# A change to a kernel

A Trainium2 kernel in raw Bass. Each change is traced through the code before it is run; then its result is given, and at the end why.

## The inputs

From the reference program:

~~~python
D_MODEL = 1024
BATCH = 1
SEQ = 1024
DEPTH = 1
D_MIX = D_MODEL
S5_WIDTH = D_MIX // 2
S5_GROUP = 16
S5_GROUPS = S5_WIDTH // S5_GROUP
S5_STATE = 64
S5_MAX_RE = -1e-4
DN_HEADS = 4
DN_HEAD_DIM = 128
DN_WIDTH = DN_HEADS * DN_HEAD_DIM
DN_CONV = 5
DN_CHUNK = 64
IN_COLS = S5_WIDTH + 4 * DN_WIDTH + 4 * DN_HEADS
N_EXPERT_GROUPS = 4
EXPERTS_PER_GROUP = 8
N_EXPERTS = N_EXPERT_GROUPS * EXPERTS_PER_GROUP
TOP_K = 2
D_EXPERT = 512
MOE_BLOCK = 128
NORM_EPS = 1e-6
kernel_name = 'hybrid_s5_gdn_hier_moe_encoder'
~~~

The reference program's inputs, by name, type and shape:

~~~text
x: float32 [1, 1024, 1024]
norm_mix: float32 [1, 1024]
w_in: float32 [1, 1024, 2576]
s5_lam_re: float32 [1, 2, 32, 64]
s5_lam_im: float32 [1, 2, 32, 64]
s5_log_dt: float32 [1, 2, 32]
s5_b_re: float32 [1, 2, 32, 64, 16]
s5_b_im: float32 [1, 2, 32, 64, 16]
s5_c_re: float32 [1, 2, 32, 16, 64]
s5_c_im: float32 [1, 2, 32, 16, 64]
s5_d: float32 [1, 512]
s5_w_glu: float32 [1, 512, 512]
s5_b_glu: float32 [1, 512]
gdn_conv_w: float32 [1, 5, 1536]
gdn_a_log: float32 [1, 2, 4]
gdn_dt_bias: float32 [1, 2, 4]
gdn_norm_w: float32 [1, 128]
w_out: float32 [1, 1024, 1024]
norm_ffn: float32 [1, 1024]
router_w_group: float32 [1, 1024, 4]
router_b_group: float32 [1, 4]
router_w_expert: float32 [1, 4, 1024, 8]
router_b_expert: float32 [1, 4, 8]
expert_w_gate: float32 [1, 32, 1024, 512]
expert_w_up: float32 [1, 32, 1024, 512]
expert_w_down: float32 [1, 32, 512, 1024]
norm_final: float32 [1024]
~~~

## The kernel

This version passes the check below. Parts that the changes do not touch are left out, as marked.

~~~python
from contextlib import ExitStack, contextmanager
import math
import concourse.bass as bass
from concourse import mybir
F32 = mybir.dt.float32
F32R = mybir.dt.float32r
I32 = mybir.dt.int32
U32 = mybir.dt.uint32
ALU = mybir.AluOpType
ACT = mybir.ActivationFunctionType
AX = mybir.AxisListType
P = 128
D = 1024
L = 1024
KT = D // P
TT = L // P
H = 4
# ... lines 18 to 21 left out
GC = 16
NS = 64
T5 = 8
NC5 = L // T5
# ... lines 26 to 32 left out
MAXB = L * 2 // P + NEXP - 1
# ... lines 34 to 36 left out
class Steps:
    def __init__(self, eng, sem):
        self.eng, self.sem, self.n = eng, sem, 0
    def __call__(self, ins):
        self.n += 1
        ins.then_inc(self.sem, 1)
        return self.n
    def done(self, n=None):
        self.eng.wait_ge(self.sem, self.n if n is None else n)
# ... lines 46 to 60 left out
def constants(core):
    c = {}
    c["ident"] = core.sb("ident", [P, P])
# ... lines 64 to 66 left out
def make_constants(pool, c, made):
    step = Steps(pool, made)
# ... lines 69 to 71 left out
    step(pool.affine_select(out=c["ident"][:], in_=one, compare_op=ALU.is_equal, fill=0.0, base=0,
                            pattern=[[1, P]], channel_multiplier=-1))
    step(pool.affine_select(out=c["upto"][0][:], in_=one, compare_op=ALU.is_ge, fill=0.0, base=0,
                            pattern=[[1, P]], channel_multiplier=-1))
    step(pool.affine_select(out=c["upto"][1][:], in_=one, compare_op=ALU.is_ge, fill=0.0, base=0,
                            pattern=[[-1, P]], channel_multiplier=1))
    for i, lv in enumerate((4, 5)):
        s, n = 2 ** lv, P // 2 ** (lv + 1)
        for d in range(2):
# ... lines 81 to 85 left out
            lo = s if d == 0 else 0
            step(pool.affine_select(out=half, in_=ones, compare_op=ALU.is_ge, fill=0.0, base=-lo,
                                    pattern=[[-2 * s, n], [0, s]], channel_multiplier=1))
            step.done()
            step(pool.affine_select(out=half, in_=half, compare_op=ALU.is_ge, fill=0.0, base=lo + s - 1,
# ... lines 91 to 93 left out
    step(pool.affine_select(out=near, in_=one.rearrange("p (b j) -> p b j", j=16), compare_op=ALU.is_ge, fill=0.0,
                            base=0, pattern=[[-16, 8], [0, 16]], channel_multiplier=1))
    step.done()
    step(pool.affine_select(out=near, in_=near, compare_op=ALU.is_ge, fill=0.0, base=15,
                            pattern=[[16, 8], [0, 16]], channel_multiplier=-1))
def in_projection(nc, core, c, a, out, tb, y_dram, filled, s5_dram, g_dram, z_dram):
    kv, qT, kT, rho = (out[n] for n in ("kv", "qT", "kT", "rho"))
    hT = [core.sb(f"hT_{w}", [P, KT, L], F32R) for w in ("hi", "lo")]
    q_rows = core.sb("q_rows", [P, TT, DW])
    work = core.sb("conv_work", [P, 2 * (L + 4) + 2 * L])
    convin = work[:, 0:2 * (L + 4)].rearrange("p (a n) -> p a n", a=2)
    acc = work[:, 2 * (L + 4):].rearrange("p (a n) -> p a n", a=2)
    u_raw = work[:, 0:KT * S5W].rearrange("p (k n) -> p k n", k=KT)
    uS = work[:, 0:NG * T5 * GC].rearrange("p (g n) -> p g n", g=NG)
    act_t = core.sb("conv_silu", [P, L])
    z_rows = act_t[:].rearrange("p (a n) -> p a n", a=2)
# ... lines 110 to 112 left out
    split = core.sb("w_split", [P, 2, 2, KT * P], F32R)
    xs = out["x_rows"]
    rows = [q_rows, kv[:, 0:TT], kv[:, TT:2 * TT]]
    early = out["w_pieces"][:]
    split_flat = split[:].rearrange("p s w n -> p (s w n)")
    ss = core.sb("x_ss", [P, TT])
    ms = core.sb("x_ms", [P, TT])
    rs = core.sb("x_rs", [P, TT])
    nss = core.sb("qk_ss", [P, 2, H, TT])
    nrt = core.sb("qk_rt", [P, 2, H, TT])
    nrs = core.sb("qk_rs", [P, 2, H, TT])
    normw = core.sb("norm_mix_w", [P, KT])
    cw_rows = core.sb("conv_w_rows", [60, P])
    cw = core.sb("conv_w", [P, 5, 12])
    mm_ps = core.ps("proj_ps", [P, 2, 2, 512])
# ... lines 128 to 134 stand in the diff
    z_ld = [core.sem(f"pj_z_ld{i}") for i in range(KT)]
    u_ld = [core.sem(f"pj_u_ld{i}") for i in range(4)]
    cv_ld = [core.sem(f"pj_conv_w_ld{i}") for i in range(2)]
    z_st = [core.sem(f"pj_z_stored{i}") for i in range(2)]
    x_rows = a["x"].rearrange("b (t p) d -> p (b t) d", p=P)
    w_in = a["w_in"][0].rearrange("(k p) n -> p k n", p=P)
    NJ = 12
    ZC = 528
    ZH = ZC // 2
    CONV = 2 * KT
# ... lines 145 to 148 left out
    t5 = s5_tables(core, c, a, s5, q_flat, kv[:].rearrange("p a n -> p (a n)"), signed[:],
                   [raw[:, 512 * n:512 * n + 512] for n in range(4)], sq[:], tr_ps, s5_dram)
    def piece(n):
# ... lines 152 to 155 left out
        if n < CONV:
            k = n - KT
            return early[:, k * D:(k + 1) * D].rearrange("p (w n) -> p w n", w=2)
        return split[:, (n - CONV + 1) % 2]
    def raw_piece(n):
        if n < KT - 1:
            return q_flat[:, ZC * n:ZC * (n + 1)]
        if n == KT - 1:
            return raw[:, 0:ZC]
        if n < CONV:
            return u_raw[:, n - KT, :]
        return raw[:, D * (n % 2):D * (n % 2) + D]
    def head_rows(i):
        return rows[i // 4][:, :, (i % 4) * P:(i % 4 + 1) * P]
    middle = {6: 0, 7: 1, 8: 3, 10: 4, 11: 5}
    ending = {7: 2, 11: 6}
    scaled_in = {4: (0,), 5: (1, 2), 6: (3,), 8: (4,), 9: (5, 6), 10: (7,)}
    kernel_at = {0: 0, 1: 1, 2: 2, 4: 3}
    with nc.Block() as block:
        @block.sync
        def _(sp):
            def load_conv(j):
                if j < 2:
                    t5.stages_free(sp)
                else:
                    sp.wait_ge(S["w_lo"], CONV + j - 1)
                sp.dma_start(raw_piece(CONV + j).rearrange("p (k n) -> p k n", k=KT),
                             w_in[:, :, 512 + P * j:512 + P * (j + 1)]).then_inc(cv_ld[j % 2], 16)
# ... lines 184 to 201 left out
            for j in range(2, NJ):
                load_conv(j)
                fill_expert_rows(sp, c, y_dram, filled, j - 2, NJ - 2)
# ... lines 205 to 213 left out
        def _(pe):
            pe.wait_ge(made, 2)
            for n in range(2 * KT):
# ... lines 217 to 220 left out
                for t in range(4):
                    mm = pe.transpose(bank[n % 4][:, t * P:(t + 1) * P],
                                      xs[:, 4 * half + t, k * P:(k + 1) * P], c["ident"][:])
# ... lines 224 to 228 left out
            for t in range(TT):
                if t % 4 == 0:
                    pe.wait_ge(S["h_lo"], KT + 2 * t)
                if t >= 2:
                    pe.wait_ge(S["projected_out"], t - 1)
                for k in range(KT):
                    if t == 0:
                        pe.wait_ge(S["w_lo"], k + 1)
                    for half in range(2):
                        mm = three(mm_ps[:, t % 2, half, 0:ZH], lambda w: hT[w][:, k, t * P:(t + 1) * P],
# ... lines 239 to 241 left out
                mm.then_inc(S["projected"], 1)
                if t == 0:
                    pe.wait_ge(S["h_lo"], 2 * KT)
                    pe.wait_ge(S["cw_ld"], 16)
                    pe.transpose(bank[3][:, 0:60], cw_rows[:], c["ident"][0:60, 0:60]).then_inc(S["cw_turned"], 1)
                    s5.turn(pe)
                if t == 6:
                    pe.wait_ge(S["cw_out"], 1)
# ... lines 250 to 252 left out
            for t in range(T5):
                pe.wait_ge(S["projected_out"], TT + t - 1)
                for k in range(KT):
                    if t == 0:
                        pe.wait_ge(S["w_lo"], KT + k + 1)
                    mm = three(mm_ps[:, t % 2, 0, :], lambda w: hT[w][:, k, t:L:T5],
                               lambda w: piece(KT + k)[:, w, :], k)
                mm.then_inc(S["projected"], 1)
                if t in (2, 4):
                    t5.turn_E(pe, t // 2 + 1)
                if t == 5:
                    pe.wait_ge(t5.turned_out, 16)
                    g.sums(pe)
            def turn(j):
                pe.wait_ge(S["silu"], j + 1)
                if j:
                    pe.wait_ge(S["rows_out"], j)
                for t in range(TT):
# ... lines 271 to 276 stand in the diff
                    pe.wait_ge(t5.kernel_out, 4)
                else:
                    pe.wait_ge(S["back_out"], i)
                for t in range(TT):
                    mm = pe.transpose(tr_ps[:, 1, t // 4, (t % 4) * P:(t % 4 + 1) * P],
                                      head_rows(i)[:, t, :], c["ident"][:])
                mm.then_inc(S["back"], 1)
            for j in range(NJ):
                n = CONV + j
                pe.wait_ge(S["w_lo"], n + 1)
                pe.wait_ge(S["projected_out"], n - 1)
                for half in range(2):
                    for k in range(KT):
# ... lines 290 to 295 stand in the diff
                        pe.wait_ge(S["projected_out"], TT + T5)
                        pe.wait_ge(g.v, 9)
                        for m in range(4 * half, 4 * half + 4):
                            t5.turn_u(pe, m, uS)
                mm.then_inc(S["projected"], 1)
                if j in kernel_at:
                    if j == 0:
                        pe.wait_ge(t5.turned_out, 24)
                    t5.multiply(pe, kernel_at[j])
                if j >= 1:
# ... lines 306 to 313 stand in the diff
                for n in range(KT * half, KT * half + KT):
                    k = n % KT
                    act.wait_ge(S["x_tr"], n + 1)
                    act.activation(hT[0][:, k, half * 512:half * 512 + 512], bank[n % 4], ACT.Copy,
                                   scale=normw[:, k:k + 1]).then_inc(S["h_hi"], 1)
            def hi_weights(n):
                if n < KT:
                    act.wait_ge(S["x_tr"], KT if n < 3 else 2 * KT)
                elif n < 2 * KT - 1:
                    act.wait_ge(S["z_eaten"], n - KT + 1)
                elif n == 2 * KT - 1:
                    act.wait_ge(S["projected"], TT)
                elif n < CONV + 2:
                    act.wait_ge(S["projected"], TT)
                else:
                    act.wait_ge(S["projected"], n - 1)
                if n < KT:
                    act.wait_ge(z_ld[n], 16)
                elif n < CONV:
                    act.wait_ge(u_ld[(n - KT) // 2], 16)
                else:
                    act.wait_ge(cv_ld[n % 2], 16 * ((n - CONV) // 2 + 1))
                act.activation(piece(n)[:, 0], raw_piece(n), ACT.Copy).then_inc(S["w_hi"], 1)
            def z_out(t):
                act.wait_ge(S["projected"], t + 1)
                if t >= 2:
                    act.wait_ge(z_st[t % 2], 16 * (t // 2))
                act.activation(z_rows[:, t % 2, 0:ZH], mm_ps[:, t % 2, 0, 0:ZH], ACT.Silu)
                act.activation(z_rows[:, t % 2, ZH:], mm_ps[:, t % 2, 1, 0:DW - ZH], ACT.Silu)
                act.activation(out["ab"][:, t, :], mm_ps[:, t % 2, 1, DW - ZH:ZH], ACT.Copy
                               ).then_inc(S["projected_out"], 1)
                act.wait_ge(S["projected_out"], t + 1)
                act.dma_start(z_dram[t], z_rows[:, t % 2, :]).then_inc(z_st[t % 2], 16)
            def u_out(t):
                act.wait_ge(S["projected"], TT + t + 1)
                act.activation(uS[:, :, t * GC:(t + 1) * GC],
                               mm_ps[:, t % 2, 0, :].rearrange("p (g q) -> p g q", q=GC), ACT.Copy
                               ).then_inc(S["projected_out"], 1)
# ... lines 352 to 367 left out
            act.wait_ge(S["cw_turned"], 1)
            act.activation(cw[:].rearrange("p a n -> p (a n)"), bank[3][:, 0:60], ACT.Copy).then_inc(S["cw_out"], 1)
# ... lines 370 to 381 left out
            for n in range(KT, CONV):
# ... lines 383 to 397 left out
            hi_weights(CONV)
            t5.signed_free(act)
            hi_weights(CONV + 1)
# ... lines 401 to 404 left out
            def rows_out(j):
                act.wait_ge(S["turned"], j + 1)
                if j == 0:
                    t5.q_rows_free(act)
                elif j == 4:
                    t5.k_rows_free(act)
                elif j == 8:
                    t5.v_rows_free(act)
                act.activation(rows[j // 4][:, :, (j % 4) * P:(j % 4 + 1) * P],
                               tr_ps[:, 0].rearrange("p a (t n) -> p (a t) n", n=P), ACT.Copy
                               ).then_inc(S["rows_out"], 1)
            def back_out(i):
                act.wait_ge(S["back"], i + 1)
                if i == 0:
                    t5.heads_free(act)
                act.activation((qT, kT)[i // 4][:, i % 4, :], tr_ps[:, 1].rearrange("p a n -> p (a n)"), ACT.Copy
# ... lines 421 to 427 stand in the diff
                if j < 2:
                    act.wait_ge(S["step"], 2)
                else:
                    act.wait_ge(S["convolved"], j - 1)
                act.activation(convin[:, j % 2, 2:2 + L], mm_ps[:, j % 2].rearrange("p a n -> p (a n)"),
                               ACT.Copy).then_inc(S["projected_out"], 1)
                if j in kernel_at:
                    t5.kernel(act, kernel_at[j])
                if j + 2 < NJ:
                    hi_weights(CONV + j + 2)
                if j >= 1:
                    rows_out(j - 1)
                if 1 <= j <= 8:
                    act.wait_ge(S["rows_out"], j)
                    if j >= 2:
                        act.wait_ge(S["summed"], j - 1)
                    act.activation(sq[:, 0:D].rearrange("p (t n) -> p t n", n=P), head_rows(j - 1), ACT.Square
                                   ).then_inc(S["squared"], 1)
                act.wait_ge(S["convolved"], j + 1)
                if j >= 1:
                    act.wait_ge(S["turned"], j)
                act.activation(act_t[:], acc[:, j % 2, :], ACT.Silu).then_inc(S["silu"], 1)
                if j in (4, 8):
                    w = j // 4 - 1
                    act.wait_ge(S["qk_ss"], w + 1)
# ... lines 453 to 460 stand in the diff
            def lo_rows(half):
                for n in range(KT * half, KT * half + KT):
                    k = n % KT
                    dve.wait_ge(S["h_hi"], n + 1)
                    dst = slice(half * 512, half * 512 + 512)
                    dve.scalar_tensor_tensor(out=hT[1][:, k, dst], in0=bank[n % 4], scalar=normw[:, k:k + 1],
                                             in1=hT[0][:, k, dst].bitcast(F32), op0=ALU.mult, op1=ALU.subtract
                                             ).then_inc(S["h_lo"], 1)
# ... lines 469 to 472 left out
            for half in range(2):
                ts = slice(4 * half, 4 * half + 4)
# ... lines 475 to 495 left out
            for n in range(KT, CONV):
                lo_weights(n)
            t5.angles(dve, 3)
            dve.wait_ge(S["projected_out"], TT)
# ... lines 500 to 504 left out
            g.decays(dve)
            g.totals(dve)
            lo_weights(CONV)
            lo_weights(CONV + 1)
            dve.wait_ge(S["projected"], TT + T5)
            t5.make_G(dve, 1)
            t5.skip(dve)
            dve.wait_ge(t5.turned, 24)
# ... lines 513 to 519 stand in the diff
                src = convin[:, j % 2, :]
                step(dve.tensor_scalar(acc[:, j % 2, :], src[:, 0:L], cw[:, 0, j:j + 1], None, ALU.mult))
                for tap in range(1, 5):
                    step.done()
                    ins = dve.scalar_tensor_tensor(out=acc[:, j % 2, :], in0=src[:, tap:tap + L],
                                                   scalar=cw[:, tap, j:j + 1], in1=acc[:, j % 2, :],
                                                   op0=ALU.mult, op1=ALU.add)
                    if tap < 4:
                        step(ins)
                ins.then_inc(S["convolved"], 1)
                if 1 <= j <= 8:
                    i = j - 1
                    dve.wait_ge(S["squared"], i + 1)
                    dve.tensor_reduce(nss[:, i // 4, i % 4, :], sq[:, 0:D].rearrange("p (t n) -> p t n", n=P),
                                      AX.X, ALU.add).then_inc(S["summed"], 1)
                if j in (4, 8):
                    dve.wait_ge(S["summed"], j)
                    w = j // 4 - 1
                    dve.tensor_scalar(nss[:, w], nss[:, w], EPS, None, ALU.add).then_inc(S["qk_ss"], 1)
                if j + 2 < NJ:
                    lo_weights(CONV + j + 2)
# ... lines 541 to 546 left out
                if j in (4, 8):
                    dve.wait_ge(S["qk_rt"], w + 1)
                    step(dve.reciprocal(nrs[:, w], nrt[:, w]))
                    step.done()
                    if w == 0:
                        step(dve.tensor_scalar(nrs[:, 0], nrs[:, 0], DH ** -0.5, None, ALU.mult))
                        step.done()
                for i in scaled_in.get(j, ()):
# ... lines 555 to 560 stand in the diff
def persistent(low, core):
    return {
        "qT": low.sb("qT", [P, H, L]),
        "rho": low.sb("s5_rho", [P, 2 * NP5]),
        "kT": core.sb("kT", [P, H, L]),
        "x_rows": scratch(core.nc, "x_rows", [P, TT, D]),
        "w_pieces": scratch(core.nc, "w_pieces", [P, KT * D], F32R),
        "kv": core.sb("kv_rows", [P, 2 * TT, DW]),
        "ab": core.sb("ab", [P, TT, 16]),
    }
def fill_expert_rows(sp, c, y_dram, filled, part, parts):
    n = L * 2 // P
    rows = y_dram[n * P:, :].rearrange("(b p) (r c) -> p b r c", p=P, c=P)
    for b in range(part, rows.shape[1], parts):
        ones = c["ones"][:].rearrange("p (r c) -> p r c", r=1).broadcast_to([P, D // P, P])
        sp.dma_start(rows[:, b], ones).then_inc(filled, 16)
class gates:
    def __init__(self, core, c, a, out, tb, bank, g_dram):
        self.c, self.a, self.tb, self.bank, self.g_dram = c, a, tb, bank, g_dram
        self.gT = core.sb("gate_sums_turned", [8 * TT, 2, P])
        self.rows_out = core.sem("gate_rows_out")
# ... lines 582 to 587 left out
    def sync(self, sp):
        for i, name in enumerate(("gdn_dt_bias", "gdn_a_log")):
# ... lines 590 to 592 left out
        self.step = Steps(dve, self.v)
# ... lines 594 to 597 left out
        t1, par, step = self.t1, self.par, self.step
# ... lines 599 to 603 left out
        step(dve.scalar_tensor_tensor(out=self.tb["g"][:], in0=t1[:], scalar=-1.0,
                                      in1=par[:, 1:2, :].broadcast_to([P, TT, 8]),
                                      op0=ALU.mult, op1=ALU.mult))
    def totals(self, dve):
        tb, step, bank = self.tb, self.step, self.bank
# ... lines 609 to 619 left out
    def spill(self, sp):
        sp.wait_ge(self.v, 8)
        for d in range(2):
            sp.dma_start(self.g_dram[d].rearrange("t h n -> (t h) n"), self.gT[:, d]).then_inc(self.rows_out, 16)
        sp.wait_ge(self.rows_out, 32)
# ... lines 625 to 667 left out
def delta_net(nc, core, c, a, out, tb, o_sum, a_dram, x_dram, g_dram, s5_dram, x1, tab_ld):
# ... lines 669 to 681 left out
    half = core.sb("blocks_half", [NB, 64])
    X = [core.ps(f"bank_x{d}", [P, H, P]) for d in range(2)]
    Y = [core.ps(f"bank_y{d}", [P, H, P]) for d in range(2)]
    V = [core.ps(f"bank_v{d}", [P, H, P]) for d in range(2)]
    O = [core.ps(f"bank_o{d}", [P, H, P]) for d in range(2)]
    names = ("kk kq absd decay masked amat attn alev t16 tt16 z zc dd tt t tt6 ks r solved vn vdec vb qs o_part "
             "av kv o o_added state a_out blk_ld tc_ld t_out").split()
    S = {n: [core.sem(f"dn_{n}{d}") for d in range(2)] for n in names}
# ... lines 690 to 693 left out
    def cols(t, d):
        ch = chunk(t, d)
        return slice(ch * P, ch * P + P)
# ... lines 697 to 700 left out
    def rows(which, t, d):
# ... lines 702 to 704 left out
    HALF = (slice(0, 64), slice(64, 128))
# ... lines 706 to 713 left out
    with nc.Block() as block:
        @block.sync
        def _(sp):
            def load_decay(t, d):
# ... lines 718 to 720 left out
                src = g_dram[d, chunk(t, d), 4 * d:4 * d + 4].rearrange("h n -> (h n)").partition_broadcast(P)
                sp.dma_start(e_b[d][:, t % 2].rearrange("p h n -> p (h n)"), src).then_inc(gb_ld[d][t % 2], 16)
# ... lines 723 to 737 left out
            def inverses(t):
                sp.wait_ge(based, t + 1)
                for d in range(2):
                    lanes = slice(32 * d, 32 * d + 32)
# ... lines 742 to 772 left out
        def _(pe):
# ... lines 774 to 780 left out
            for name, t, d in delta_schedule():
# ... lines 782 to 800 left out
                elif name in ("turn4", "turn5"):
                    wait("tt", d, 2 * t + (1 if name == "turn4" else 2))
                    for h in range(H):
                        mm = pe.transpose(X[d][:, h, :], tt_b[d][:, b, h, :], c["ident"][:])
# ... lines 805 to 812 left out
                elif name == "z6":
                    wait("t_out", d, 2 * t + 2)
                    wait("amat", d, t + 1)
                    lo, up = late(d), early(d)
                    for h in range(H):
                        mm = pe.matmul(X[d][up, h, 0:64], ab_b[d][lo, b, h, up], tt_b[d][lo, b, h, lo],
# ... lines 819 to 843 left out
                elif name == "new_state":
                    wait("o_part", d, t + 1)
                    heads(O[d], lambda h: rows(0, t, d)[:, h, :], lambda h: vd_b[d][:, 0, h, :]
                          ).then_inc(S["kv"][d], 1)
        @block.vector
        def _(dve):
# ... lines 850 to 890 left out
            for name, t, d in delta_schedule():
                ch, b = chunk(t, d), t % 2
                if name == "kk":
# ... lines 894 to 898 left out
                    for h in range(H):
                        ins = dve.scalar_tensor_tensor(out=ab_b[d][:, b, h, :], in0=O[d][:, h, :],
                                                       scalar=head_col("nbeta", t, d, h), in1=e_b[d][:, b, h, :],
                                                       op0=ALU.mult, op1=ALU.mult)
                    ins.then_inc(S["amat"][d], 1)
# ... lines 904 to 918 left out
                elif name == "read_k":
# ... lines 920 to 922 left out
                    for h in range(H):
                        ins = dve.scalar_tensor_tensor(out=r_b[d][:, 0, h, :], in0=V[d][:, h, :],
                                                       scalar=head_col("nbetaG", t, d, h), in1=vb_b[d][:, 0, h, :],
                                                       op0=ALU.mult, op1=ALU.add)
                    ins.then_inc(S["r"][d], 1)
# ... lines 928 to 932 left out
                elif name == "new_state":
                    wait("kv", d, t + 1)
                    wait("state", d, t + 1)
                    for h in range(H):
                        ins = dve.scalar_tensor_tensor(out=s_b[d][:, 0, h, :], in0=s_b[d][:, 0, h, :],
                                                       scalar=head_col("eTot", t, d, h), in1=O[d][:, h, :],
                                                       op0=ALU.mult, op1=ALU.add)
                    ins.then_inc(S["state"][d], 1)
        @block.scalar
        def _(act):
# ... lines 943 to 945 left out
            for name, t, d in delta_schedule():
                b, up = t % 2, early(d)
                if name == "decay":
                    act.wait_ge(gb_ld[d][b], 16 * (t // 2 + 1))
                    for h in range(H):
                        ins = act.activation(e_b[d][:, b, h, :], e_b[d][:, b, h, :], ACT.Abs, scale=-1.0,
                                             bias=head_col("G", t, d, h))
                    ins.then_inc(S["absd"][d], 1)
                    wait("absd", d, t + 1)
                    act.activation(e_b[d][:, b], e_b[d][:, b], ACT.Exp, scale=-1.0).then_inc(S["decay"][d], 1)
                elif name in ("z4", "z5"):
# ... lines 957 to 959 left out
                    act.activation(z_b[d][:, 0], X[d][:], ACT.Copy).then_inc(S["zc"][d], 1)
                elif name == "z6":
                    wait("z", d, 3 * t + 3)
                    wait("dd", d, 3 * t + 2)
                    act.activation(z_b[d][up, 0, :, 0:64], X[d][up, :, 0:64], ACT.Copy).then_inc(S["zc"][d], 1)
                elif name == "turn4":
                    wait("t", d, 2 * t + 1)
                    wait("dd", d, 3 * t)
                    act.activation(t_b[d][:, 0], X[d][:], ACT.Copy).then_inc(S["t_out"][d], 1)
                elif name == "turn5":
                    wait("t", d, 2 * t + 2)
                    wait("dd", d, 3 * t + 2)
                    act.activation(t_b[d][up, 0, :, up], X[d][up, :, up], ACT.Copy).then_inc(S["t_out"][d], 1)
                elif name == "d6":
                    wait("dd", d, 3 * t + 3)
                    act.activation(tt_b[d][up, b, :, late(d)], Y[d][up, :, 0:64], ACT.Copy).then_inc(S["tt6"][d], 1)
                elif name == "solve":
                    wait("solved", d, t + 1)
                    wait("av", d, t)
                    act.activation(vn_b[d][:, 0], V[d][:], ACT.Copy).then_inc(S["vn"][d], 1)
                    wait("kv", d, t)
                    for h in range(H):
                        ins = act.activation(vd_b[d][:, 0, h, :], V[d][:, h, :], ACT.Copy,
                                             scale=head_col("kdec", t, d, h))
                    ins.then_inc(S["vdec"][d], 1)
                elif name == "read_q":
# ... lines 986 to 988 left out
                    for h in range(H):
                        ins = act.activation(tmp_b[d][:, 0, h, :], O[d][:, h, :], ACT.Copy,
                                             scale=head_col("eG", t, d, h))
                    ins.then_inc(S["o_part"][d], 1)
        @block.gpsimd
        def _(pool):
# ... lines 995 to 1006 left out
            for name, t, d in delta_schedule():
# ... lines 1008 to 1015 left out
                elif name == "vb":
                    wait("r", d, t)
                    pool.tensor_tensor(vb_b[d][:, 0], rows(1, t, d), per_head(tb["beta"], t, d), ALU.mult
# ... lines 1019 to 1027 left out
                elif name == "add_o" and t >= TT // 2:
                    wait("o", d, t + 1)
                    wait("o", 1 - d, TT - t)
                    acc = o_sum[:, ch, :].rearrange("p (h n) -> p h n", h=H)
                    pool.tensor_tensor(acc, acc, tmp_b[d][:, 0], ALU.add).then_inc(S["o_added"][d], 1)
# ... lines 1033 to 1045 left out
class s5_discretised:
    def __init__(self, core, c, a, space, results, rho, banks):
        DJ = 2 * NP5
# ... lines 1049 to 1069 left out
    def loads(self, eng):
        a, ld = self.a, self.ld
        for i, n in enumerate(("s5_lam_re", "s5_lam_im")):
            eng.dma_start(self.raw[:, i, :], a[n][0].rearrange("d (j a) n -> (d j) (a n)", a=2)).then_inc(ld, 16)
        eng.dma_start(self.ldt, a["s5_log_dt"][0].rearrange("d (j a) -> (d j) a", a=2)).then_inc(ld, 16)
        for i, n in enumerate(("s5_b_re", "s5_b_im")):
            eng.dma_start(self.B[:, i], a[n][0].rearrange("d (j a) n q -> (a n) (d j) q", a=2)).then_inc(ld, 16)
        for i, n in enumerate(("s5_c_re", "s5_c_im")):
            for d in range(2):
                for half in range(2):
                    src = a[n][0, d].rearrange("(h j a) p n -> h a j p n", h=2, a=2)[half]
                    for x in range(2):
                        dst = self.Cn[:, 4 * i + 2 * d + half, NS * x:NS * x + NS]
                        eng.dma_start(dst, src[x]).then_inc(ld, 16)
    def turn(self, pe):
        DJ, ident = 2 * NP5, self.c["ident"]
        pe.wait_ge(self.ld, 16 * self.N_LD)
        pe.wait_ge(self.v, 1)
        for i in range(3):
            mm = pe.transpose(self.banks[0][:, i * DJ:(i + 1) * DJ], self.raw[:, i, :], ident[0:DJ, 0:DJ])
        mm.then_inc(self.m, 1)
        for i in range(8):
            mm = pe.transpose(self.banks[1 + i // 4][:, (i % 4) * P:(i % 4 + 1) * P], self.Cn[:, i, :], ident[:])
        mm.then_inc(self.m, 1)
    def act_part(self, act, part):
        s, lam, DJ = self.s, self.lam, 2 * NP5
        if part == 0:
            act.wait_ge(self.m, 1)
            act.activation(lam.rearrange("p i n -> p (i n)"), self.banks[0][:, 0:3 * DJ], ACT.Copy
# ... lines 1099 to 1108 left out
        elif part == 3:
            C = s5_cooked(self.cooked)["C"]
            act.wait_ge(self.m, 2)
            for i in range(8):
                ri, d, half = i // 4, (i // 2) % 2, i % 2
                dj = NP5 * d + 8 * half
                act.activation(C[:, ri, dj:dj + 8, :], self.banks[1 + i // 4][:, (i % 4) * P:(i % 4 + 1) * P]
                               .rearrange("p (j q) -> p j q", q=GC), ACT.Copy).then_inc(self.ev, 1)
    def first(self, dve):
        self.step = Steps(dve, self.v)
# ... lines 1119 to 1122 left out
        DJ, s, lam, step, made = 2 * NP5, self.s, self.lam, self.step, self.made
# ... lines 1124 to 1142 left out
        step(STT(out=s[:, TH], in0=s[:, T1], scalar=-6.28125, in1=s[:, TH], op0=ALU.mult, op1=ALU.add))
        step.done()
        step(STT(out=s[:, TH], in0=s[:, T1], scalar=-(TWO_PI - 6.28125), in1=s[:, TH],
                 op0=ALU.mult, op1=ALU.add))
# ... lines 1147 to 1159 left out
        step(STT(out=s[:, EM], in0=s[:, TN], scalar=2.0, in1=s[:, T2], op0=ALU.mult, op1=ALU.mult))
# ... lines 1161 to 1164 left out
        step(STT(out=s[:, T1], in0=s[:, SH], scalar=-2.0, in1=s[:, SH], op0=ALU.mult, op1=ALU.mult))
# ... lines 1166 to 1225 left out
class s5_tables:
    HJ = NP5 // 2
    def __init__(self, core, c, a, s5, q_rows, kv, signed, stages, tmp, tr_ps, dram):
        self.core, self.c, self.a, self.s5, self.dram = core, c, a, s5, dram
# ... lines 1230 to 1247 left out
        self.S = {n: core.sem("s5t_" + n) for n in names}
        self.turned, self.turned_out, self.kernel_out = (self.S[n] for n in ("turned", "turned_out", "kernel_out"))
# ... lines 1250 to 1283 left out
    def store(self, pool):
        S = self.S
# ... lines 1286 to 1298 left out
        def store_M(hf):
            pool.wait_ge(S["kernel"], hf + 1)
            for t in range(T5):
                for h in range(2):
                    dst = self.dram[self.HJ * hf:self.HJ * (hf + 1), t * GC:(t + 1) * GC,
                                    S5_M + P * h:S5_M + P * (h + 1)].rearrange("j p n -> p j n")
                    src = self.KK[hf][h * GC:(h + 1) * GC, :, T5 - 1 - t:2 * T5 - 1 - t, :]
                    pool.dma_start(dst, src.rearrange("p j k q -> p j (k q)")).then_inc(S["m_st"], 16)
# ... lines 1307 to 1315 left out
    def turn_E(self, pe, u):
        S = self.S
# ... lines 1318 to 1320 left out
        for b in range(4):
# ... lines 1322 to 1325 left out
            mm.then_inc(S["turned"], 1)
    def turn_u(self, pe, m, uS):
# ... lines 1328 to 1331 left out
        mm.then_inc(self.S["turned"], 1)
    def multiply(self, pe, u):
        S = self.S
# ... lines 1335 to 1345 left out
    def E_out(self, act, u):
        S = self.S
        for n in range(4 * u, 4 * u + 4):
            slot, turn = n % len(self.stage), n // len(self.stage)
            act.wait_ge(S["turned"], n + 1)
            if turn:
                act.wait_ge(self.e_st[slot], 16 * turn)
            act.activation(self.stage[slot], self.banks[n % 4], ACT.Copy).then_inc(S["turned_out"], 1)
    def u_out(self, act, m):
        S = self.S
        act.wait_ge(S["turned"], 17 + m)
        act.activation(self.q_rows[:, 512 * m:512 * m + 512], self.banks[m % 4], ACT.Copy).then_inc(S["turned_out"], 1)
# ... lines 1358 to 1366 left out
    def store_u(self, sp, half):
        sp.wait_ge(self.S["turned_out"], 20 + 4 * half)
        dst = self.dram[8 * half:8 * half + 8, :, S5_U:S5_COLS]
        src = self.q_rows[:, 2048 * half:2048 * half + 2048]
# ... lines 1371 to 1376 left out
        S = self.S
# ... lines 1378 to 1384 left out
    def kernel(self, act, u):
        S = self.S
        KK = self.KK[u // 2]
        act.wait_ge(S["k_mm"], u + 1)
        if u % 2 == 0:
            act.activation(KK[:, :, 0:T5, :], self.kp, ACT.Copy).then_inc(S["kernel_out"], 1)
        else:
            act.activation(KK[:, :, T5:, :], self.kp[:, :, 1:T5, :], ACT.Copy).then_inc(S["k_part"], 1)
# ... lines 1393 to 1405 left out
        S = self.S
        self.step = step = Steps(dve, S["v"])
        step(dve.memset(self.half_pi[:], math.pi / 2))
        step(dve.tensor_tensor(self.dm[:], self.c["ident"][0:2 * GC, 0:GC], self.c["ident"][0:2 * GC, GC:2 * GC],
                               ALU.add))
    def after(self, dve, dst, x, y, op, mark=None):
        self.step.done()
        ins = dve.tensor_tensor(dst, x, y, op)
        if mark is None:
            self.step(ins)
        else:
            ins.then_inc(self.S[mark], 1)
    def make_E(self, dve, u):
        d, hf = self.unit(u)
        if u >= 2:
            dve.wait_ge(self.S["turned"], 4 * (u - 1))
# ... lines 1422 to 1434 left out
        S = self.S
# ... lines 1436 to 1448 left out
    def make_BD(self, dve, u):
        S = self.S
# ... lines 1451 to 1455 left out
        for h in range(2):
            rows = slice(NS * h, NS * h + NS)
# ... lines 1458 to 1460 left out
        S = self.S
# ... lines 1462 to 1483 left out
        step, S = self.step, self.S
# ... lines 1485 to 1489 left out
    def kernel_middle(self, dve, hf):
        S, KK = self.S, self.KK[hf]
# ... lines 1492 to 1507 left out
def s5_and_projection(nc, core, c, a, s5_dram, ring, tab_ld, rho, yT, x1, wo, wo_hi, wo_lo, o_sum, after_sum, z_dram, ydn,
# ... lines 1509 to 1513 left out
    back = core.sb("s5_back", [P, 2, 2, 2, 2, NC5])
# ... lines 1515 to 1539 left out
    mm_ps = tps[:].rearrange("p (s a) n -> p s a n", s=2)
# ... lines 1541 to 1543 left out
    S = {n: core.sem("s5m_" + n) for n in names}
# ... lines 1545 to 1562 left out
    with nc.Block() as block:
        @block.sync
        def _(sp):
# ... lines 1566 to 1597 left out
            sp.wait_ge(filled, 16 * (MAXB + 1 - L * 2 // P))
# ... lines 1599 to 1601 left out
        def _(pe):
            def inputs(j):
# ... lines 1604 to 1606 left out
                for d in range(2):
                    for ri in range(2):
                        for h in range(2):
                            u = row("u", j)[:, h, :]
                            rows = slice(NS * h, NS * h + NS)
# ... lines 1612 to 1614 left out
            def outputs(j):
# ... lines 1616 to 1621 left out
                for d in range(2):
                    g_re, g_im = (row("G", j)[:, ri, d, (1 - d) * GC:(1 - d) * GC + P] for ri in range(2))
                    for s, ri, g in ((0, 0, g_re), (1, 1, g_re), (1, 0, g_im), (0, 1, g_im)):
                        for h in range(2):
                            rows = slice(NS * h, NS * h + NS)
# ... lines 1627 to 1629 left out
            def turn_y(k):
                for half in range(2):
# ... lines 1632 to 1637 left out
                    mm.then_inc(S["turned"], 1)
# ... lines 1639 to 1653 left out
            def project(t):
# ... lines 1655 to 1658 left out
                for n, (k, half) in enumerate(PIECES):
# ... lines 1660 to 1663 left out
                    hi, lo = y_hi[:, t % 2, k, :], y_lo[:, t % 2, k, :]
# ... lines 1665 to 1669 left out
            def route(t):
                pe.wait_ge(Q["h"], t + 1)
                for half in range(2):
# ... lines 1673 to 1680 left out
                    mm.then_inc(Q["turned"], 1)
# ... lines 1682 to 1722 left out
        def _(dve):
            for s in range(2):
                dve.memset(back[:, s, :, 0, :, 0:1], 0.0).then_inc(S["out"], 1)
                dve.memset(back[:, s, :, 1, :, NC5 - 1:NC5], 0.0).then_inc(S["out"], 1)
# ... lines 1727 to 1752 left out
            dve.wait_ge(S["squared"], TT * H)
# ... lines 1754 to 1773 left out
            for t in range(TT):
# ... lines 1775 to 1784 left out
                if t >= 2:
                    dve.wait_ge(store[t % 2], 16 * (t // 2))
                    dve.wait_ge(Q["turned"], 2 * (t - 1))
# ... lines 1788 to 1823 left out
        def _(act):
            yv = ys[:].rearrange("p t (j h q) -> p h j t q", j=NP5, h=2)
            def rows_out(n):
                act.wait_ge(S["ymm"], 4 * (n + 1))
                for h in range(2):
                    act.activation(yv[:, h, 4 * n:4 * n + 4], yps[:, n % 2, h].rearrange("p j (t q) -> p j t q", t=T5),
                                   ACT.Copy).then_inc(S["yout"], 1)
            def gated_out(t):
                act.wait_ge(S["gated_turned"], t + 1)
                act.activation(ydn[:, :, t * P:(t + 1) * P], gps[:, t % 2, :].rearrange("p (h n) -> p h n", h=H),
                               ACT.Copy, scale=nw[:, 0:1]).then_inc(S["gated_out"], 1)
# ... lines 1835 to 1838 left out
            def split_w(n):
                k, half = PIECES[n]
                act.activation(piece(wo_hi, k, half), piece(wo, k, half), ACT.Copy).then_inc(Q["w_hi"], 1)
            def split_y(t, part):
# ... lines 1843 to 1848 left out
                act.activation(y_part(y_hi, t, part), y_piece(t, part), ACT.Copy).then_inc(Q["y_hi"], 1)
            def turned(t):
                for half in range(2):
                    n = 2 * t + half
                    act.wait_ge(Q["turned"], n + 1)
# ... lines 1854 to 1859 left out
            for j in range(NP5):
# ... lines 1861 to 1865 left out
                for n in (2 * j, 2 * j + 1):
                    t, h = n // H, n % H
                    act.activation(o_sq[:], o_sum[:, t, h * DH:(h + 1) * DH], ACT.Square, accum_out=ss[:, t, h:h + 1]
                                   ).then_inc(S["squared"], 1)
                    act.wait_ge(S["squared"], n + 1)
# ... lines 1871 to 1876 left out
            for k in range(4):
                for half in range(2):
                    n = 2 * k + half
                    act.wait_ge(S["turned"], n + 1)
# ... lines 1881 to 1927 left out
def router(nc, core, c, a, logits, rt, wg, wu, early):
# ... lines 1929 to 1953 left out
    pg, v, s, m, hit = (core.sem("r_" + n) for n in "pool dve act pe hit".split())
# ... lines 1955 to 1960 left out
    with nc.Block() as block:
# ... lines 1962 to 1983 left out
        def _(pe):
# ... lines 1985 to 1990 left out
            pe.transpose(ps[0:NEXP, 3, 0:P], blocks[:, 1], c["ident"][:]).then_inc(m, 1)
# ... lines 1992 to 1999 left out
        def _(dve):
            step = Steps(dve, v)
            TTo = dve.tensor_tensor
            def seq(ins_of, mark=None):
                step.done()
                ins = ins_of()
                if mark is None:
                    step(ins)
                else:
                    ins.then_inc(mark, 1)
# ... lines 2010 to 2082 left out
def experts(nc, core, c, a, rt, h_dram, y_dram, wg, wu, early, x1, out):
# ... lines 2084 to 2090 left out
    RING = 4
    PIECE = KT * DE // 2
    hi = core.sb("w_hi", [P, RING, PIECE], F32R)
    at_end = scratch(nc, "at_end", [P, RING * PIECE])
    lo = core.sb("w_lo", [P, RING, PIECE], F32R)
# ... lines 2096 to 2104 left out
    S = {n: core.sem("ex_" + n) for n in names}
# ... lines 2106 to 2136 left out
        w, half = ((wg, wu, wd)[j // 2], j % 2)
# ... lines 2138 to 2151 left out
    with nc.Block() as block:
# ... lines 2153 to 2192 left out
        def _(pool):
            count = pool.value_load(rt["count"][0:1, 0:1], min_val=16, max_val=MAXB)
            def gather(s, b, wait_idx):
                pool.tensor_copy(idx[:, s:s + 1], rt["slot_tok"][:, bass.ds(b, 1)]).then_inc(S["idx"], 1)
                pool.wait_ge(S["idx"], wait_idx)
                pool.sem_inc(S["turn"], 1)
# ... lines 2199 to 2212 left out
            pool.sem_inc(S["turn"], 1)
# ... lines 2214 to 2217 left out
            pool.sem_inc(S["turn"], 1)
# ... lines 2219 to 2227 left out
        def _(pe):
# ... lines 2229 to 2282 left out
            with pairs(pe, count) as i:
                for b, s in odd_and_even(i):
                    with pe.If(b < count):
                        pe.wait_ge(S["xT_lo"], b + 1)
                        pe.wait_ge(S["silu"], b)
# ... lines 2288 to 2323 left out
        def _(act):
# ... lines 2325 to 2328 left out
            def rows_out(b):
                act.wait_ge(S["x_turned"], b + 1)
                act.activation(xT_hi[:].rearrange("p k n -> p (k n)"), x_ps[:].rearrange("p a n -> p (a n)"),
                               ACT.Copy).then_inc(S["xT_hi"], 1)
            def split(s, j, loaded, mm_count):
                act.wait_ge(ld[j], loaded)
                if mm_count is not None:
                    act.wait_ge(S["piece_mm"], mm_count)
                act.activation(hi[:, slot(s, j), :], flat(j), ACT.Copy).then_inc(S["piece_hi"], 1)
            def silu(mm_count):
                act.wait_ge(S["piece_mm"], mm_count)
                act.activation(sg[:], g_ps, ACT.Silu).then_inc(S["silu"], 1)
# ... lines 2341 to 2351 left out
            with pairs(act, count) as i:
                for b, s in odd_and_even(i):
# ... lines 2354 to 2375 left out
                    with act.If(b == count):
                        act.wait_ge(S["picked_mm"], 1)
                        act.activation(pick[:].rearrange("p t n -> p (t n)"), x_ps[:].rearrange("p a n -> p (a n)"),
                                       ACT.Copy).then_inc(S["picked"], 1)
# ... lines 2380 to 2399 left out
        def _(dve):
# ... lines 2401 to 2411 left out
            def hidden(b, mm_count):
                dve.wait_ge(S["piece_mm"], mm_count)
                dve.wait_ge(S["silu"], b + 1)
# ... lines 2415 to 2497 left out
def hybrid_encoder(nc, a, out):
# ... lines 2499 to 2501 left out
    g_dram = nc.dram_tensor("gate_sums", [2, TT, 2 * H, P], F32).ap()
    a_dram = nc.dram_tensor("delta_blocks", [TT, 2, P * H * P + P], F32).ap()
    x_dram = nc.dram_tensor("delta_inverses", [TT, 2, 2, 8 * H, 256], F32).ap()
    y_dram = nc.dram_tensor("expert_rows_dram", [(MAXB + 1) * P, D], F32).ap()
    with ExitStack() as whole:
        core = Core(nc, whole)
# ... lines 2508 to 2568 left out
~~~

## The check

Each version is built for the chip and then run in the instruction-level simulator with its race detector on. The run must end, and the outputs must be finite and agree with the reference within bounds. A version can fail by a data race, a semaphore race, a deadlock, NaN or inf, wrong values, a read of memory that it has not written, or a refusal by the build. The simulator fills memory that was never written with NaN and refuses most reads of bytes that still belong to an earlier tile.

## Change 1, to the kernel above

~~~diff
--- before.py
+++ after.py
@@ -128,7 +128,7 @@
     tr_ps = core.ps("turn_ps", [P, 2, 2, 512])
     bank = [tr_ps[:, n // 2, n % 2, :] for n in range(4)]
     names = ("made par_ld cw_ld x_sq x_ms x_rt x_h x_tr h_hi h_lo w_hi w_lo step z_eaten projected projected_out "
-             "cw_turned cw_out convolved silu turned rows_out squared summed qk_ss qk_rt scaled back back_out").split()
+             "cw_turned cw_out first_half convolved silu turned rows_out squared summed qk_ss qk_rt scaled back back_out").split()
     S = {n: core.sem("pj_" + n) for n in names}
     made = S["made"]
     x_ld = [core.sem(f"pj_x_ld{i}") for i in range(4)]
@@ -271,6 +271,12 @@
                     mm = pe.transpose(tr_ps[:, 0, t // 4, (t % 4) * P:(t % 4 + 1) * P],
                                       act_t[:, t * P:(t + 1) * P], c["ident"][:])
                 mm.then_inc(S["turned"], 1)
+            def turn_half(half):
+                pe.wait_ge(S["silu"], NJ + half)
+                for t in range(4 * half, 4 * half + 4):
+                    mm = pe.transpose(tr_ps[:, 0, half, (t % 4) * P:(t % 4 + 1) * P],
+                                      act_t[:, t * P:(t + 1) * P], c["ident"][:])
+                mm.then_inc(S["turned"], 1)
             def back(i):
                 pe.wait_ge(S["scaled"], i + 1)
                 if i == 0:
@@ -290,6 +296,8 @@
                         mm = three(mm_ps[:, j % 2, half, :],
                                    lambda w: piece(n)[:, w, k * P:(k + 1) * P],
                                    lambda w: hT[w][:, k, half * 512:half * 512 + 512], k)
+                    if half == 0 and j == NJ - 1:
+                        mm.then_inc(S["first_half"], 1)
                     if half == 0 and j in middle:
                         back(middle[j])
                     if j == 0:
@@ -306,8 +314,10 @@
                     turn(j - 1)
                 if j in ending:
                     back(ending[j])
-            turn(NJ - 1)
+            pe.wait_ge(S["rows_out"], NJ - 1)
+            turn_half(0)
             back(7)
+            turn_half(1)
         @block.scalar
         def _(act):
             def hi_rows(half):
@@ -421,7 +431,7 @@
                                ).then_inc(S["back_out"], 1)
             for s in range(2):
                 act.wait_ge(z_st[s], 16 * TT // 2)
-            for j in range(NJ):
+            for j in range(NJ - 1):
                 if j in middle:
                     back_out(middle[j])
                 act.wait_ge(S["projected"], CONV + j + 1)
@@ -453,8 +463,32 @@
                     act.activation(nrt[:, w], nss[:, w], ACT.Sqrt).then_inc(S["qk_rt"], 1)
                 if j in ending:
                     back_out(ending[j])
-            rows_out(NJ - 1)
+            j = NJ - 1
+            act.wait_ge(S["convolved"], j - 1)
+            for half in range(2):
+                if half:
+                    act.wait_ge(S["projected"], CONV + j + 1)
+                else:
+                    act.wait_ge(S["first_half"], 1)
+                act.activation(convin[:, j % 2, 2 + 512 * half:514 + 512 * half], mm_ps[:, j % 2, half, :], ACT.Copy
+                               ).then_inc(S["projected_out"], 1)
+                if half == 0:
+                    back_out(middle[j])
+            rows_out(j - 1)
+            def silu_half(half):
+                act.wait_ge(S["convolved"], j + half + 1)
+                cut = slice(512 * half, 512 * half + 512)
+                act.activation(act_t[:, cut], acc[:, j % 2, cut], ACT.Silu).then_inc(S["silu"], 1)
+            act.wait_ge(S["turned"], j)
+            silu_half(0)
+            back_out(ending[j])
+            silu_half(1)
             back_out(7)
+            for half in range(2):
+                act.wait_ge(S["turned"], j + half + 1)
+                act.activation(rows[j // 4][:, 4 * half:4 * half + 4, (j % 4) * P:(j % 4 + 1) * P],
+                               tr_ps[:, 0, half].rearrange("p (t n) -> p t n", n=P), ACT.Copy
+                               ).then_inc(S["rows_out"], 1)
         @block.vector
         def _(dve):
             step = Steps(dve, S["step"])
@@ -513,7 +547,7 @@
             step(dve.memset(convin[:, :, 0:2], 0.0))
             step(dve.memset(convin[:, :, L + 2:L + 4], 0.0))
             dve.wait_ge(S["cw_out"], 1)
-            for j in range(NJ):
+            for j in range(NJ - 1):
                 dve.wait_ge(S["projected_out"], CONV + j + 1)
                 if j >= 2:
                     dve.wait_ge(S["silu"], j - 1)
@@ -555,6 +589,20 @@
                     dve.wait_ge(S["rows_out"], i + 1)
                     scale = nrs[:, i // 4, i % 4, :].rearrange("p (t o) -> p t o", o=1).broadcast_to([P, TT, P])
                     dve.tensor_tensor(head_rows(i), head_rows(i), scale, ALU.mult).then_inc(S["scaled"], 1)
+            j = NJ - 1
+            dve.wait_ge(S["silu"], j - 1)
+            src = convin[:, j % 2, :]
+            for half, (lo, hi) in enumerate(((0, 512 - 2), (512 - 2, L))):
+                dve.wait_ge(S["projected_out"], CONV + j + half + 1)
+                step(dve.tensor_scalar(acc[:, j % 2, lo:hi], src[:, lo:hi], cw[:, 0, j:j + 1], None, ALU.mult))
+                for tap in range(1, 5):
+                    step.done()
+                    ins = dve.scalar_tensor_tensor(out=acc[:, j % 2, lo:hi], in0=src[:, tap + lo:tap + hi],
+                                                   scalar=cw[:, tap, j:j + 1], in1=acc[:, j % 2, lo:hi],
+                                                   op0=ALU.mult, op1=ALU.add)
+                    if tap < 4:
+                        step(ins)
+                ins.then_inc(S["convolved"], 1)
 def scratch(nc, name, shape, dt=F32, side="left"):
     with ExitStack() as s:
         return Core(nc, s).sb(name, shape, dt, side=side)
~~~

### Trace

1. Hunks in order.
   - A semaphore `first_half` is added.
   - PE gains `turn_half(half)`, which reads half of `act_t`, writes bank `tr_ps[:, 0, half]` and increments `turned`.
   - For `j == NJ - 1`, half 0's last matmul increments `first_half`.
   - PE's closing `turn(NJ - 1)` becomes `turn_half(0)`, `back(7)`, `turn_half(1)` behind a `rows_out` wait.
   - ACT's loop stops at j = 10. Its tail copies `mm_ps` to `convin` by halves, runs SiLU by halves from `acc` to `act_t`, and copies the row halves out.
   - DVE's loop stops at j = 10. Its tail convolves columns 0:510, then 510:1024.

2. `first_half` and the PSUM banks. Could ACT read a bank that PE still writes? With j = 11 the slot is 1. ACT reads `mm_ps[:, 1, 0, :]` after `first_half` reaches 1, while PE goes on to `mm_ps[:, 1, 1, :]`. Each half is 512 fp32, one 2 KiB bank, so the two differ. The Trainium skill's page on TensorE says matmuls complete in program order, so the last k's increment covers half 0. Half 1 waits for `projected` 28, which is 16 + 12. Closed.

3. `projected_out` counts. z gives 8 and u gives 8, making 16 = CONV. Loops j = 0..10 bring it to 27, and the tail gives 28 and 29. DVE waits `CONV + j + half + 1`, which is 28 then 29. PE at j = 11 waits n-1 = 26, the copy of j = 9, the previous user of slot 1. All increments come from ACT. The counts agree.

4. `convin` reuse. ACT writes slot 1 after `convolved` >= 10, so the convolution of j = 9 has finished with it. Half 0 writes columns 2:514 and half 1 writes 514:1026. DVE's first part reads at most `src[:, 4:514]`, since tap 4 adds 4 to lo = 0 and hi = 510. That ends exactly where half 0 ends, so ACT's half 1 write does not touch it. The second part reads 510:1028 after 29, and columns 1026:1028 were zeroed by the memset. This cut at 510 is exact for the input side.

5. DVE's own order. `silu` >= 10 means SiLU of j = 9 has read `acc[:, 1]`, so it may be overwritten. Within a part each tap calls `step.done()` after the previous step. The second part's `tensor_scalar` writes 510:1024, disjoint from the first part's last write to 0:510. `convolved` is 11 after the loop, then 12 and 13. Shapes match: 510 and 514 columns on both operands and output.

6. Could the new queues lock? `back(5)` needs `scaled` 6, reached at DVE's j = 9, and `back_out` 5, reached at ACT's j = 10. ACT copies half 0, then `back_out(5)` waits `back` 6, which PE gives right after `first_half`. PE then finishes half 1 and gives `projected` 28. `turn(10)` needs `silu` 11 and `rows_out` 10, both from ACT's j = 10. ACT's `rows_out(10)` needs `turned` 11, given by `turn(10)`. PE's `back(6)` needs `scaled` 7 and `back_out` 6, both available. PE then waits `rows_out` 11 and `silu` 12. ACT reaches `silu_half(0)` before `back_out(6)`, and that SiLU needs only `convolved` 12. `back(7)` needs `scaled` 8 and `back_out` 7, and `silu_half(1)` needs `convolved` 13. Nothing closes a cycle.

7. `act_t` and `tr_ps`. `turn(10)` has read `act_t` when `turned` is 11, and ACT waits for that before `silu_half(0)`. `turn_half(0)` reads columns 0:512 after `silu` 12, while `silu_half(1)` writes 512:1024. The PE wait on `rows_out` 11 frees both banks of `tr_ps[:, 0]`. `turned` reaches 12 and 13, and ACT reads bank `half` after each one. `back(7)` uses `tr_ps[:, 1]`, other banks. The final row slices cover t = 0:4 and 4:8 of `rows[2]`, columns 384:512. These places hold.

8. `acc` between DVE and ACT. Does `convolved` 12 cover all that `silu_half(0)` reads? ACT uses `cut = slice(512 * half, 512 * half + 512)`, so half 0 reads `acc[:, 1, 0:512]`. DVE's first part, whose last tap makes `convolved` 12, wrote only `acc[:, 1, 0:510]`. Columns 510 and 511 belong to the second part, which signals 13. The cut at 510 correct for `convin` in step 4 is not the cut that SiLU uses.

9. Does another line order those two columns? DVE's second part waits only `projected_out` 29 and its own `step`. ACT made 29 before it issued `silu_half(0)`, so that wait does not order DVE after the SiLU. DVE has no later wait on `silu`; its last is the value 10. ACT has no wait on 13 before the first SiLU, and no wait on `step` there. PE's `turned` 11 comes from `turn(10)` and carries nothing about the second part. DVE's five writes to columns 510:512 and ACT's read are therefore unordered in both directions.

10. Consequence in values. If SiLU runs early, columns 510 and 511 hold the convolution of j = 9 or a partial tap sum. They go through `turn_half(0)` into rows 510 and 511 of v head 3. Those bytes are written and finite, so NaN is not expected. Wrong values follow only on some timings, whereas the missing order is there on all of them.

11. Remaining checks. Operands stay SBUF or PSUM fp32 on ACT and DVE, and only one semaphore is added with no buffer. Lines 541 to 546 of the DVE loop are left out, so what they did at j = 11 is not judged. The sole fault found is the two-column overlap. It is present on every schedule and the race detector meets it at the access itself, ahead of any comparison of outputs. The forecast is a data race on `acc[:, 1, 510:512]`.

Verdict before the run: it fails with a data race (chance of passing: 3 in 100).

### Result

The version failed with a data race.

~~~text
RaceCondition: Single-core race (core 0)
READ(conv_work) without proper synchronization with prior op WRITE(conv_work) which is DVE instruction #291, but this READ is only synchronized with DVE instructions through #290.
Prior Instruction I-3118 : DVE TensorScalarPtr wait:S[pj_projected_out]>=29 out=[dt.float32@conv_work_set+3590:[[4104, 128], [1, 514]]] in=[dt.float32@conv_work_set+1538:[[4104, 128], [1, 514]], dt.float32@conv_w_set+11:[[60, 128], [1, 1]]] op0=AluOpType.mult reverse0=False op1=AluOpType.bypass reverse1=False apply_transpose=False is_tensor_scalar_addr=False is_scalar_tensor_tensor=False is_tensor_tensor_scan=False negate_second_output=False  update:S[pj_step]++1
Current Instruction I-2503 : ACT Activation wait:S[pj_convolved]>=12 out=[dt.float32@conv_silu_set:[[1024, 128], [1, 512]]] in=[dt.float32@conv_work_set+3080:[[4104, 128], [1, 512]], 0, 1, 0] func=ActivationFunctionType.Silu  update:S[pj_silu]++1
~~~

## Trying a fix

Step 8 found this: I-2503, waiting `pj_convolved` 12, reads 512 columns at offset 3080; I-3118 (DVE #291, beyond synchronized #290) writes from 3590, column 510. SiLU needs DVE's cut; transpose tile 3 and its bank's reader must then wait for the second part.

~~~diff
--- before.py
+++ after.py
@@ -274,6 +274,6 @@
             def turn_half(half):
                 pe.wait_ge(S["silu"], NJ + half)
-                for t in range(4 * half, 4 * half + 4):
-                    mm = pe.transpose(tr_ps[:, 0, half, (t % 4) * P:(t % 4 + 1) * P],
+                for t in range(3 * half, 3 + 5 * half):
+                    mm = pe.transpose(tr_ps[:, 0, t // 4, (t % 4) * P:(t % 4 + 1) * P],
                                       act_t[:, t * P:(t + 1) * P], c["ident"][:])
                 mm.then_inc(S["turned"], 1)
@@ -478,5 +478,5 @@
             def silu_half(half):
                 act.wait_ge(S["convolved"], j + half + 1)
-                cut = slice(512 * half, 512 * half + 512)
+                cut = slice(510 * half, 510 + 514 * half)
                 act.activation(act_t[:, cut], acc[:, j % 2, cut], ACT.Silu).then_inc(S["silu"], 1)
             act.wait_ge(S["turned"], j)
@@ -486,5 +486,5 @@
             back_out(7)
             for half in range(2):
-                act.wait_ge(S["turned"], j + half + 1)
+                act.wait_ge(S["turned"], j + 2)
                 act.activation(rows[j // 4][:, 4 * half:4 * half + 4, (j % 4) * P:(j % 4 + 1) * P],
                                tr_ps[:, 0, half].rearrange("p (t n) -> p t n", n=P), ACT.Copy
~~~

SiLU now reads 0:510 after count 12 and 510:1024 after 13. PE first turns tiles 0 to 2, columns 0:384, then tiles 3 to 7 after `silu` 13. Both row copies wait for `turned` 13, so ACT never reads bank 0 while PE writes tile 3. Increment totals are unchanged, and no wait closes a cycle. The remaining risk is a second fault in the tail, or something the omitted DVE lines 541 to 546 did at j = 11. Chance of passing: 88 in 100.

The patched version passed the check.

The run confirms that SiLU in DVE's cut, with tile 3 turned in the second part, gives ordered accesses and accepted outputs in the simulator; the patched version was not run on a chip. The patch cures the fault. It gives up tile 3's place in the first turn and the copy of row half 0 ahead of `turn_half(1)`. The three hunks were run only together, so none is proven alone.

## Why change 1 failed

The rule: a count vouches only for the columns written before its increment, so a reader that nothing else orders against the writer must stay inside those columns or wait for the count that covers the rest. The Trainium skill's overview says engines run in parallel and synchronise only through semaphores.

Before the change, DVE gave one `convolved` per head, after tap 4 over all L columns, and ACT waited for it. On a chip two columns could be stale or partly summed (not run).

The trace in hindsight. The forecast was right. Steps 8 and 9 decided it and hold: the 510 cut against SiLU's 0:512, then the missing order in both directions. Step 10's values remain untested, since the run stopped at the race. Step 11 left the omitted DVE lines unjudged, and the verdict did not need them. The simulator named no deadlock and no PSUM conflict before this race; the patched version keeps the `first_half` wait and the `projected_out` counts and passed, which supports steps 2, 3 and 6 in the simulator.

To carry over. When a convolution is split so that its input halo fits, check each later reader against the exact columns that its semaphore value covers. It may read fewer, as the patched first turn does with 0:384, but whatever spans the cut, such as transpose tile 3, needs the later count.
